# A change to a kernel

A Trainium2 kernel in raw Bass. Each change is traced through the code before it is run; then its result is given, and at the end why.

## The inputs

From the reference program:

~~~python
D_MODEL = 1024
BATCH = 1
SEQ = 2048
DEPTH = 1
CTX_LEN = 256
GRID_W = 64
D_MIX = D_MODEL
D_MLSTM = D_MIX // 2
D_HYENA = D_MIX - D_MLSTM
MLSTM_HEADS = 4
MLSTM_HEAD_DIM = D_MLSTM // MLSTM_HEADS
MLSTM_CHUNK = 64
N_GATES = 4 * MLSTM_HEADS
SHORT_CONV = 3
HYENA_ORDER = 2
FILTER_BANDS = 8
FILTER_EMB = 1 + 2 * FILTER_BANDS
FILTER_HIDDEN = 64
DECAY_TARGET = 1e-2
FAST_DECAY_PCT = 0.3
SLOW_DECAY_PCT = 1.5
MIN_DECAY = math.log(DECAY_TARGET) / SLOW_DECAY_PCT
MAX_DECAY = math.log(DECAY_TARGET) / FAST_DECAY_PCT
RMS_EPS = 1e-6
SPLIT_SIZES = [2 * D_MLSTM, D_MLSTM, D_MLSTM, D_MLSTM, N_GATES, (HYENA_ORDER + 1) * D_HYENA, D_HYENA]
D_IN = sum(SPLIT_SIZES)
kernel_name = "hybrid_mlstm_hyena_prefix_dit"
~~~

The reference program's inputs, by name, type and shape:

~~~text
x: float32 [1, 2048, 1024]
c: float32 [1, 1024]
ctx: float32 [1, 256, 1024]
c_ctx: float32 [1024]
w_mod: float32 [1, 1024, 3072]
b_mod: float32 [1, 3072]
pre_gain: float32 [1, 1024]
post_gain: float32 [1, 1024]
w_in: float32 [1, 1024, 4624]
b_gates: float32 [1, 16]
conv_qk_w: float32 [1, 3, 1024]
conv_qk_b: float32 [1, 1024]
mh_gain: float32 [1, 512]
hy_conv_w: float32 [1, 3, 1536]
hy_conv_b: float32 [1, 1536]
filt_w1: float32 [1, 17, 64]
filt_b1: float32 [1, 64]
filt_freq: float32 [1, 2, 64]
filt_w2: float32 [1, 64, 64]
filt_b2: float32 [1, 64]
filt_w3: float32 [1, 64, 1024]
filt_bias: float32 [1, 2, 512]
w_out: float32 [1, 1024, 1024]
~~~

## The kernel

This version passes the check below. Parts that the changes do not touch are left out, as marked.

~~~python
from collections import namedtuple
from contextlib import ExitStack
import math
import numpy as np
import concourse.bass as bass
from concourse import mybir
from concourse.alu_op_type import AluOpType as ALU
ACT = mybir.ActivationFunctionType
AX = mybir.AxisListType
F32 = mybir.dt.float32
F32R = mybir.dt.float32r
P = 128
D = 1024
KD = D // P
T_LAT, T_CTX = 2048, 256
T_ALL = T_CTX + T_LAT
NT_CTX, NT_LAT = T_CTX // P, T_LAT // P
# ... lines 18 to 21 left out
CH = 512
EPS = 1e-6
SLOT = 256
N_SLOTS = 18
TILE = 512
HID = 64
HALF_T = T_LAT // 2
# ... lines 29 to 32 left out
N2 = 16
# ... lines 34 to 36 left out
NQ = K1 // 4
def sem_maker(nc, ctx):
    return lambda name: ctx.enter_context(nc.semaphore(name))
def mem_makers(nc, ctx):
    sb = lambda name, shape, dt=F32: ctx.enter_context(nc.sbuf_tensor(name, shape, dt))
    ps = lambda name, shape, dt=F32: ctx.enter_context(nc.psum_tensor(name, shape, dt))
# ... lines 43 to 45 left out
def wait_count(engine, sem, g, per, const):
    if not isinstance(g, int):
        engine.wait_ge(sem, g * per + const)
    elif per * g + const > 0:
        engine.wait_ge(sem, per * g + const)
# ... lines 51 to 74 left out
def project(nc, d, s, svec, hidden):
    with ExitStack() as ctx:
        sb, ps = mem_makers(nc, ctx)
        sem = sem_maker(nc, ctx)
# ... lines 79 to 82 left out
        stage = sb("stage", [P, 3, KD, SLOT])
# ... lines 84 to 92 left out
        feats = second[0:2 * 17, 0:HALF_T]
# ... lines 94 to 111 left out
        ones = spare[:, 0:P]
# ... lines 113 to 122 left out
        rows = [work[:, 0:D], work[:, D:2 * D]] + \
            [stage[:, 2, :, :].rearrange("p k n -> p (k n)")[:, i * D:(i + 1) * D] for i in range(2)]
        bank = [ps(f"bank{i}", [P, TILE]) for i in range(8)]
# ... lines 126 to 459 left out
        def _(act):
            act.wait_ge(small_loaded, 16 * 6)
            act.activation(svec[:, :, :], cvec[:, :, :], ACT.Silu).then_inc(svec_ready, 1)
            def square(j):
                act.wait_ge(x_loaded[row_of(j)], 16 * rows_before(j))
                act.activation(h_lo[:, :, bass.ts(j, P)], rows[row_of(j)].rearrange("p (k t) -> p k t", k=KD),
                               ACT.Square, accum_out=sumsq[:, j:j + 1]).then_inc(ssq_ready, 1)
# ... lines 467 to 589 left out
            def sines(layer):
                for j in range(2):
                    cut = slice(j * TILE, (j + 1) * TILE)
# ... lines 593 to 611 left out
        def _(pool):
            def root(j):
                pool.wait_ge(ssq_ready, j + 1)
                pool.tensor_tensor(rstd[:, j:j + 1], sumsq[:, j:j + 1], power[:, 1:2], ALU.add)\
                    .then_inc(eps_added, 1)
                pool.wait_ge(eps_added, j + 1)
                pool.tensor_tensor(rstd[:, j:j + 1], rstd[:, j:j + 1], power[:, 0:1], ALU.pow)\
                    .then_inc(rstd_ready, 1)
            def low(j):
# ... lines 621 to 640 left out
        def _(dve):
# ... lines 642 to 694 left out
            for n in range(K_TILES + 1):
# ... lines 696 to 699 left out
                if n:
                    m, _, width = k_tile(n - 1)
# ... lines 702 to 716 left out
            def scan_rows():
                row = lambda t, dr, back=False: t[:, dr, ::-1] if back else t[:, dr, :]
# ... lines 719 to 765 left out
            def finish_gate():
                dve.wait_ge(bias_in, 32)
                for c in range(2):
                    cut = slice(c * TILE, (c + 1) * TILE)
# ... lines 770 to 795 left out
            def reduced(layer):
                if layer == 0:
                    dve.wait_ge(cols_out, 16)
                for step in range(6):
                    for j in range(2):
                        cut = slice(j * TILE, (j + 1) * TILE)
# ... lines 802 to 825 left out
def mixer(nc, d, s, out):
    with ExitStack() as ctx:
        sb, ps = mem_makers(nc, ctx)
        sem = sem_maker(nc, ctx)
# ... lines 830 to 866 left out
        root = sb("root_o", [P, 2])
# ... lines 868 to 923 left out
        squared = sem("squared_o")
# ... lines 925 to 941 left out
        def _(sp):
# ... lines 943 to 969 left out
            def load_rows(n):
                b, t = n % 2, lat(n)
                for dr in range(2):
                    src = s["rows"][dr].rearrange("(h c) t -> c h t", h=HEADS)
# ... lines 974 to 1034 left out
        def _(pool):
# ... lines 1036 to 1099 left out
        def _(pe):
# ... lines 1101 to 1143 left out
            def out_part(ks):
                for c in range(2):
                    o, cut = acc[c][:, :], slice(c * TILE, (c + 1) * TILE)
# ... lines 1147 to 1200 left out
        def _(act):
            act.wait_ge(cols_in, 16)
            def weigh_forward(c):
# ... lines 1204 to 1206 left out
                for hd in range(HEADS):
                    ins = act.activation(kw[:, c % 2, 0, hd, :], psK[c % 2][:, hd, :], ACT.Copy,
                                         scale=column(0, 1, c, hd))
# ... lines 1210 to 1266 left out
            def high_hyena(n):
# ... lines 1268 to 1270 left out
                act.copy(y_hi[:, HEADS:KD, :], yh[:, n % 2]).then_inc(yh_hi, 1)
            def high_mlstm(n):
# ... lines 1273 to 1275 left out
                act.copy(y_hi[:, 0:HEADS, :], psY[:, :, :]).then_inc(ym_hi, 1)
# ... lines 1277 to 1296 left out
        def _(dve):
# ... lines 1298 to 1319 left out
            def low_wo(k):
                dve.wait_ge(wo_high, k + 1)
                dve.scalar_tensor_tensor(w_lo[:, k, :], stage_w[:, k, :], gains[:, k:k + 1],
                                         w_hi[:, k, :].bitcast(F32), ALU.mult, ALU.subtract).then_inc(wo_low_m, 1)
# ... lines 1324 to 1343 left out
            def heads_out(n):
# ... lines 1345 to 1352 left out
                dve.scalar_tensor_tensor(dn, size, -1.0, floor, ALU.mult, ALU.max).then_inc(den_step, 1)
# ... lines 1354 to 1358 left out
                dve.tensor_tensor(h.rearrange("p (a b) v -> p a b v", a=2), psN[:, 0, :, :, 0:DH],
                                  dn[:, 0].unsqueeze(3).to_broadcast([P, 2, 2, DH]), ALU.mult).then_inc(h_step, 1)
# ... lines 1361 to 1365 left out
            def products(n):
                dve.wait_ge(s_ready, n + 1)
                dve.wait_ge(e_ready, 2 * n + 2)
                if n:
                    dve.wait_ge(num_ready, n)
                for dr in range(2):
                    ins = dve.tensor_tensor(pm[:, dr], psS[:, :, :], E[:, dr], ALU.mult)
                ins.then_inc(p_ready, 1)
# ... lines 1374 to 1389 left out
            def gate_out(n):
# ... lines 1391 to 1395 left out
                for c in range(2):
                    cut = slice(c * TILE, (c + 1) * TILE)
                    dve.wait_ge(squared, 2 * n + c + 1)
                    dve.tensor_tensor(z[:, b, cut], acc[c][:, :], gate[:, cut], ALU.mult).then_inc(z_ready, 1)
# ... lines 1400 to 1421 left out
                    gate_out(n - 2)
                if n >= 2:
                    residual(n - 2)
GROUPS = CH // P
# ... lines 1426 to 1473 stand in the diff
    places, free, counts = {}, dict(earlier), {"act": 0, "dve": 0}
    for i, tile in enumerate(tiles):
        e, bank = taker(tile), (start + i) % BANKS
        counts[e] += 1
# ... lines 1478 to 1501 stand in the diff
        total = sb("total", [P, P])
        H = sb("H", [P, 2, NQ, P])
        spectrum = sb("spectrum", [P, NQ, P])
        xin = sb("xin", [P, T_LAT])
        x2 = sb("x2", [P, T_LAT])
        zh = sb("zh", [P, T_LAT])
        nat = sb("nat", [P, N2, P])
        x1 = sb("x1", [P, N2, P])
        B = sb("B", [P, NQ, 8, N2])
# ... lines 1511 to 1521 stand in the diff
        const_set = sem("const_set_h")
        group_in = sem("group_in")
# ... lines 1524 to 1531 stand in the diff
        f_scaled = sem("f_scaled")
        f_ready = sem("f_ready")
        gated = sem("gated_h")
        y_out = sem("y_out_h")
        block = ctx.enter_context(nc.Block())
# ... lines 1537 to 1543 stand in the diff
            else:
                wait_count(engine, summed, g, len(GROUP), len(PROLOGUE) + place(g, tile).nth)
            return place(g, tile).bank
        def wait_taken(engine, g, tile, groups_ago=0):
            if tile[0] == "P":
                at = IN_PROLOGUE[tile]
                engine.wait_ge(taken[at.taken_by], at.count)
                return
            at = IN_GROUP[tile] if groups_ago else place(g, tile)
            e = at.taken_by
            wait_count(engine, taken[e], g, TAKEN[e], FIRST[e] + at.count - groups_ago * TAKEN[e])
        def wait_all_taken(engine, g, u, stage, tiles):
            for t in (tiles - 2, tiles - 1):
                wait_taken(engine, g, (u, stage, t))
        def wait_bank(g, tile):
            at = place(g, tile)
            if at.before:
                e, n = at.before
                if tile[0] == "P":
                    nc.tensor.wait_ge(taken[e], n)
                else:
                    wait_count(nc.tensor, taken[e], g, TAKEN[e], FIRST[e] + n)
            return at.bank
# ... lines 1567 to 1573 stand in the diff
                sp.dma_start(xin[:, :], s["hy"][block_row]).then_inc(x_in, 16)
            def load_gates(g):
                sp.dma_start(x2[:, :], s["hy"][g + 2 * GROUPS]).then_inc(gates_in, 16)
                sp.dma_start(zh[:, :], s["zh"][g]).then_inc(gates_in, 16)
            load_group(0)
            sp.dma_start(ident[:, :], d["ident"]).then_inc(start_in, 16)
# ... lines 1580 to 1586 stand in the diff
            load_gates(0)
            def spread_spectrum(g, u):
                for t in range(Q_TILES):
                    wait_taken(sp, g, (u, "f_inner", t))
                    for part in range(2):
                        src = spectrum[part * HALF_P:(part + 1) * HALF_P, 4 * t:4 * t + 4, :]
                        for half in range(2):
# ... lines 1594 to 1628 stand in the diff
                dst = by_k1[wait_bank(g, tile)]
                for i in range(2):
                    mm = pe.matmul(dst[:, i, :, :].rearrange("p a q -> p (a q)"), src[:, 2 * t + i, :], outer[:, :],
                                   start=True, stop=True)
                mm.then_inc(summed, 1)
            def turn_x(g, u):
                for t in range(F_TILES):
                    dst = by_four[wait_bank(g, (u, "turn", t))]
                    for i in range(4):
                        mm = pe.transpose(dst[:, i, :], xin[:, 4 * t + i:T_LAT:N2], ident[:, :])
                    mm.then_inc(summed, 1)
            def to_rows(g, tile, src, t):
                dst = by_four[wait_bank(g, tile)]
# ... lines 1642 to 1686 stand in the diff
                            wait_taken(pe, g, (0, "back", t // 2))
                        elif isinstance(g, int) and g == 0:
                            wait_taken(pe, g, ("P", "turn", t // 2))
                        else:
                            wait_taken(pe, g, (1, "turn", t // 2), 1)
                    outer_tile(g, (o, "x_outer", t), nat, t)
                if more:
                    wait_count(pe, x_in, g, 32, 32 + 16 * o)
                    turn_x(g, o)
                wait_all_taken(pe, g, o, "x_outer", S_TILES)
# ... lines 1697 to 1727 stand in the diff
                        for r in range(2):
                            dst = by_four[wait_bank(g, (o, "back_rows", 2 * t + r))]
                            for i in range(4):
                                mm = pe.transpose(dst[0:K1, i, :], Bi[:, N2 * r + 4 * t + i, :, :].rearrange("c q j -> c (q j)"),
                                                  ident[:, :])
                            mm.then_inc(summed, 1)
                    if t:
                        n2 = 4 * (t - 1)
                        wait_taken(pe, g, (o, "back_rows", 2 * t - 1))
                        dst = by_four[wait_bank(g, (o, "back", t - 1))]
# ... lines 1738 to 1741 left out
                                               start=(r == 0), stop=(r == 1))
                        else:
                            for i in range(4):
                                for r in range(2):
# ... lines 1746 to 1760 stand in the diff
        def _(act):
# ... lines 1762 to 1776 stand in the diff
                    take(g, (u, "turn", t), dst[:, 4 * t:4 * t + 4])
# ... lines 1778 to 1817 stand in the diff
                src = by_four[wait_filled(dve, g, tile)]
                dve.tensor_copy(dst, src).then_inc(taken["dve"], 1)
            def take_outer(g, u, stage, dst):
                for t in range(1, S_TILES, 2):
                    src = by_k1[wait_filled(dve, g, (u, stage, t))]
                    dve.tensor_copy(outer_view(dst, t), src).then_inc(taken["dve"], 1)
# ... lines 1824 to 1888 stand in the diff
                    for t in (F_TILES - 2, F_TILES - 1):
                        wait_taken(dve, g, (0, "turn", t))
                for t in range(F_TILES):
                    tile = by_four[wait_filled(dve, g, (o, "back", t))]
                    if o:
                        y = x2[:, :].rearrange("p (t n) -> p n t", n=N2)[:, 4 * t:4 * t + 4, :]
                        ins = dve.tensor_tensor(y, tile, y, ALU.mult)
# ... lines 1896 to 1910 stand in the diff
        "hy": (3 * GROUPS, P, T_LAT),
        "ozh": (2, NT_LAT, P, CH), "zh": (GROUPS, P, T_LAT), "rows": (2, HEADS * NT, P), "small": (2, 4, HEADS * NT),
        "gate": (1, D), "cols": (P, 6 * HC),
        "y": (NT_LAT, P, GROUPS, P),
    }
    s = {k: nc.dram_tensor(f"s_{k}", v, F32).ap() for k, v in scratch.items()}
    with ExitStack() as ctx:
        svec = ctx.enter_context(nc.sbuf_tensor("svec", [P, KD, 2], F32))
        with nc.sbuf_tensor("hidden", [P, HALF_T], F32) as hidden:
# ... lines 1920 to 1926 left out
def dft_tables():
# ... lines 1928 to 1931 left out
    fwd = np.zeros((NQ, 4, 2, N2, 4, 2, N2))
    inv = np.zeros((NQ, 4, 2, N2, 4, 2, N2))
    for q in range(NQ):
        for j in range(4):
            a = -2 * np.pi * (n2[:, None] * (NQ * j + q + 0.5) / N + n2[:, None] * k2 / N2)
            c, z = np.cos(a), np.sin(a)
            fwd[q, j, 0, :, j, 0, :], fwd[q, j, 1, :, j, 0, :] = c, -z
            fwd[q, j, 0, :, j, 1, :], fwd[q, j, 1, :, j, 1, :] = z, c
# ... lines 1940 to 1953 stand in the diff
    f = np.float32
    pos = np.arange(T_LAT, dtype=f)
    bands = np.arange(1, 9, dtype=f)
    ang = f(2.0 * math.pi / T_LAT) * pos[:, None] * bands[None, :]
    feats = np.concatenate([(pos / f(T_LAT))[:, None], np.sin(ang), np.cos(ang)], -1).astype(f)
    lo, hi = math.log(1e-2) / 1.5, math.log(1e-2) / 0.3
    rates = np.abs(np.linspace(lo, hi, CH, dtype=f))
# ... lines 1961 to 1967 stand in the diff
    out[:w.shape[0], :w.shape[1]] = w
    out[w.shape[0]:, w.shape[1]:] = w
    return out
def lay_out(a):
# ... lines 1972 to 1980 left out
    for kind in range(4):
        at = slice(32 * kind, 32 * kind + HEADS)
        w_gate[:, :, at] = g[:, kind * HEADS:(kind + 1) * HEADS].reshape(KD, P, HEADS).transpose(1, 0, 2)
        gbias[at, 0] = a["b_gates"][0, kind * HEADS:(kind + 1) * HEADS]
    wm = a["w_mod"][0].reshape(KD, P, 3 * D // SLOT, SLOT).transpose(2, 1, 0, 3)
# ... lines 1986 to 1995 stand in the diff
    before = row[:, None] <= row[None, :]
    far = np.float32(1e30)
    out = {
# ... lines 1999 to 2026 left out
~~~

## The check

Each version is built for the chip and then run in the instruction-level simulator with its race detector on. The run must end, and the outputs must be finite and agree with the reference within bounds. A version can fail by a data race, a semaphore race, a deadlock, NaN or inf, wrong values, a read of memory that it has not written, or a refusal by the build. The simulator fills memory that was never written with NaN and refuses most reads of bytes that still belong to an earlier tile. The race detector takes semaphore waits and drains, with what follows from them, as order. Queue order serves between TensorE's matmuls and transposes, except in the row-tile case below; on another engine it does not order a compute instruction's write after an earlier compute instruction's read, whatever the distance. It also counts as data races, when nothing orders them, two engines on one PSUM bank and 32-partition quadrant, reads included; two matmuls from different row tiles of one tiling mode into one bank and quadrant; and two Pool instructions in which different Q7 cores both read or both write the same 16 partitions, the cores being counted from each operand's start partition. A wait on an engine's compute instruction covers its earlier compute instructions. Most reads of SBUF or PSUM bytes last written under another tensor's name are refused, padding included.

## Change 1, to the kernel above

~~~diff
--- before.py
+++ after.py
@@ -1426,48 +1426,60 @@
 S_TILES = N2 // 2
 Q_TILES = NQ // 4
 F_TILES = N2 // 4
+W_TILES = N2 // 2
 HALF_P = P // 2
-NORM_AFTER = 2
+NORM_AFTER = 4
 BANKS = 8
-def filter_start(u):
-    return [(u, "in_time", t) for t in range(F_TILES)]
+def inner_pairs(u, norm):
+    tiles = []
+    for t in range(Q_TILES):
+        tiles += [(u, "inverse", t)] if u != "P" else []
+        tiles += [(u, "f_inner", t)]
+        tiles += [(u, "norm", norm)] if norm is not None and t == NORM_AFTER else []
+    return tiles
 def filter_outer_tiles(u):
     return [(u, "f_outer", t) for t in range(S_TILES)]
-def filter_inner_tiles(u):
+def inner_and_outer(o):
     tiles = []
-    for t in range(Q_TILES + 1):
-        tiles += [(u, "f_rows", t)] if t < Q_TILES else []
-        tiles += [(u, "f_inner", t - 1)] if t else []
+    for t in range(Q_TILES):
+        tiles += [(o, "x_inner", t)]
+        tiles += filter_outer_tiles(o)[S_TILES * t // (Q_TILES - 1):S_TILES * (t + 1) // (Q_TILES - 1)]
     return tiles
+def in_time_tiles(u):
+    return [(u, "in_time", t) for t in range(W_TILES)]
+def filter_rows_tiles(u):
+    return [(u, "f_rows", t) for t in range(Q_TILES)]
 def prologue_tiles():
     turn = [("P", "turn", t) for t in range(F_TILES)]
-    return filter_start("P") + turn + [("P", "norm", 0)] + filter_outer_tiles("P") + filter_inner_tiles("P")
-def unit_tiles(o, more):
+    start = in_time_tiles("P") + turn + [("P", "norm", 0)] + filter_outer_tiles("P") + [("P", "norm", 1)]
+    return start + filter_rows_tiles("P") + inner_pairs("P", None)
+def unit_tiles(o, ahead):
+    more = ahead or o == 0
     tiles = [(o, "x_outer", t) for t in range(S_TILES)]
     tiles += [(o, "turn", t) for t in range(F_TILES)] if more else []
     tiles += [(o, "x_rows", t) for t in range(Q_TILES)]
-    tiles += filter_start(o) if more else []
-    for t in range(Q_TILES + 1):
-        tiles += [(o, "x_inner", t)] if t < Q_TILES else []
-        tiles += [(o, "inverse", t - 1)] if t else []
-        tiles += [(o, "norm", 0)] if more and t == NORM_AFTER else []
-    tiles += filter_outer_tiles(o) if more else []
+    if more:
+        tiles += inner_and_outer(o) + filter_rows_tiles(o)
+        tiles += in_time_tiles(o) if ahead and o == 0 else []
+        tiles += inner_pairs(o, 0 if ahead else None)
+    else:
+        tiles += [(o, "x_inner", t) for t in range(Q_TILES)]
+        tiles += [(o, "inverse", t) for t in range(Q_TILES)]
     for t in range(F_TILES + 1):
         tiles += [(o, "back_rows", 2 * t + r) for r in range(2)] if t < F_TILES else []
         tiles += [(o, "back", t - 1)] if t else []
-    return tiles + (filter_inner_tiles(o) if more else [])
+    return tiles
 def taker(tile):
     _, stage, t = tile
-    if stage in ("in_time", "x_inner", "back", "f_inner"):
+    if stage in ("in_time", "x_inner", "back"):
         return "dve"
-    if stage in ("x_outer", "f_outer", "turn", "x_rows") and t % 2:
+    if stage in ("x_outer", "turn", "x_rows", "f_inner") and t % 2:
         return "dve"
     return "act"
 Place = namedtuple("Place", "nth bank taken_by count before")
 PROLOGUE = prologue_tiles()
 GROUP = unit_tiles(0, True) + unit_tiles(1, True)
-TAIL = unit_tiles(0, True) + unit_tiles(1, False)
-POSITIONS = -(-len(GROUP) // BANKS) * BANKS
+TAIL = unit_tiles(0, False) + unit_tiles(1, False)
 TAKEN = {e: sum(taker(tile) == e for tile in GROUP) for e in ("act", "dve")}
 FIRST = {e: sum(taker(tile) == e for tile in PROLOGUE) for e in ("act", "dve")}
 def placed(tiles, start, earlier):
@@ -1478,24 +1490,27 @@
         places[tile] = Place(i + 1, bank, e, counts[e], free.get(bank))
         free[bank] = (e, counts[e])
     return places, {bank: (e, n - counts[e]) for bank, (e, n) in free.items()}
-IN_PROLOGUE, LEFT = placed(PROLOGUE, len(GROUP) - len(PROLOGUE), {})
-IN_GROUP, LEFT_BY_GROUP = placed(GROUP, 0, LEFT)
-IN_TAIL, _ = placed(TAIL, 0, LEFT)
-assert LEFT == LEFT_BY_GROUP
+IN_PROLOGUE, LEFT = placed(PROLOGUE, -len(PROLOGUE), {})
+IN_FIRST, LEFT_BY_GROUP = placed(GROUP, 0, LEFT)
+IN_GROUP, _ = placed(GROUP, 0, LEFT_BY_GROUP)
+IN_TAIL, _ = placed(TAIL, 0, LEFT_BY_GROUP)
 def hyena(nc, d, s, hidden):
     with ExitStack() as ctx:
         sb, ps = mem_makers(nc, ctx)
         sem = sem_maker(nc, ctx)
-        tables = sb("tables", [P, 3, NQ, P])
+        tables = sb("tables", [P, 2, NQ, P])
         outer = sb("outer", [P, 2 * K1])
         back = sb("back", [K1, 2, P])
         ident = sb("ident_h", [P, P])
         ones = sb("ones_h", [P, P])
         guard = sb("guard_h", [P, 1])
-        w3 = sb("w3", [P, 2, 2, P])
+        layer = sb("layer", [P, 2, HALF_T], F32R)
+        w3 = sb("w3", [P, 2 * P])
+        w3_hi = sb("w3_hi", [P, 2 * P], F32R)
+        w3_lo = sb("w3_lo", [P, 2 * P], F32R)
         fb = sb("fb", [P, 2, P])
         window = sb("window", [P, N2, P])
-        f = sb("f", [P, N2, P])
+        f = sb("f", [P, 2, N2, P])
         Bf = sb("Bf", [P, NQ, 8, N2])
         A2f = sb("A2f", [P, NQ, P])
         sums = sb("sums", [P, P])
@@ -1511,11 +1526,14 @@
         Bi = B[:, :, :, :].rearrange("p q a n -> p (q a n)").rearrange("p (m q j) -> p m q j", q=NQ, j=4)
         A2 = sb("A2", [P, NQ, P])
         Ai = sb("Ai", [K1, 2, N2, P])
-        prod = sb("prod", [P, 2, 2, 4, P])
-        sqr = Bf[:, :, :, :].rearrange("p q a n -> p (q a n)")[:, 0:N2 * P].rearrange("p (n c) -> p n c", n=N2)
+        prod = sb("prod", [P, NQ, P])
+        crossed = hidden[:, :].rearrange("p (b q c) -> p b q c", b=2, q=4)
+        def squares_in(buffer):
+            return buffer[:, :, :, :].rearrange("p q a n -> p (q a n)")[:, 0:N2 * P].rearrange("p (n c) -> p n c", n=N2)
         bank = [ps(f"bank_h{i}", [P, TILE]) for i in range(BANKS)]
         by_four = [b[:, :].rearrange("p (b n) -> p b n", b=4) for b in bank]
         by_k1 = [b[:, 0:4 * K1].rearrange("p (b a q) -> p b a q", b=2, a=8) for b in bank]
+        by_order = [b[:, :].rearrange("p (n o c) -> p n o c", n=2, o=2) for b in bank]
         start_in = sem("start_in")
         filter_in = sem("filter_in")
         const_in = sem("const_in_h")
@@ -1524,8 +1542,13 @@
         x_in = sem("x_in")
         gates_in = sem("gates_in")
         spread_in = [sem(f"spread_in{t}") for t in range(Q_TILES)]
+        layer_hi = sem("layer_hi")
+        layer_lo = sem("layer_lo")
+        w3_high = sem("w3_high")
+        w3_low = sem("w3_low")
         summed = sem("tile_summed")
         taken = {"act": sem("taken_act"), "dve": sem("taken_dve")}
+        added = sem("prod_added")
         squared = sem("squared")
         n2_summed = sem("n2_summed")
         scale_ready = sem("scale_ready")
@@ -1537,7 +1560,9 @@
         def place(g, tile):
             if tile[0] == "P":
                 return IN_PROLOGUE[tile]
-            return IN_TAIL[tile] if isinstance(g, int) and g == GROUPS - 1 else IN_GROUP[tile]
+            if not isinstance(g, int):
+                return IN_GROUP[tile]
+            return IN_FIRST[tile] if g == 0 else IN_TAIL[tile]
         def wait_filled(engine, g, tile):
             if tile[0] == "P":
                 engine.wait_ge(summed, IN_PROLOGUE[tile].nth)
@@ -1567,7 +1592,7 @@
         @block.sync
         def _(sp):
             def load_group(g):
-                sp.dma_start(w3[:, :, :, :], d["fw3"][g]).then_inc(group_in, 16)
+                sp.dma_start(w3[:, :], d["fw3"][g]).then_inc(group_in, 16)
                 sp.dma_start(window[:, :, :], d["window"][g]).then_inc(group_in, 16)
                 sp.dma_start(fb[P // 2:P // 2 + 1, :, :], d["fbias"][g]).then_inc(group_in, 16)
             def load_x(block_row):
@@ -1580,7 +1605,7 @@
             load_x(0)
             sp.dma_start(outer[:, :], d["outer"].rearrange("p a k -> p (a k)")).then_inc(start_in, 16)
             sp.dma_start(tables[:, 0, :, :], d["tables"][:, 0]).then_inc(filter_in, 16)
-            for dst, src in ((tables[:, 1:3, :, :], d["tables"][:, 1:3]), (back[:, :, :], d["back"])):
+            for dst, src in ((tables[:, 1, :, :], d["tables"][:, 1]), (back[:, :, :], d["back"])):
                 sp.dma_start(dst, src).then_inc(const_in, 16)
             wait_filled(sp, 0, ("P", "turn", F_TILES - 1))
             load_x(GROUPS)
@@ -1594,35 +1619,45 @@
                             sp.dma_start(H[half * HALF_P:(half + 1) * HALF_P, part, 4 * t:4 * t + 4, :], src)\
                               .then_inc(spread_in[t], 16)
             spread_spectrum(0, "P")
-            def body(g, last):
-                if not last:
+            def body(g, ahead):
+                if ahead:
                     wait_filled(sp, g, (0, "turn", F_TILES - 1))
                     load_x(g + 1)
                     wait_count(sp, f_ready, g, 2, 2)
                     load_group(g + 1)
                 spread_spectrum(g, 0)
-                if not last:
+                if ahead:
                     wait_filled(sp, g, (1, "turn", F_TILES - 1))
                     load_x(g + (GROUPS + 1))
+                    spread_spectrum(g, 1)
                 wait_taken(sp, g, (1, "back", F_TILES - 1))
                 sp.dma_start(s["y"][:, :, g, :].rearrange("c p t -> p c t"),
                              x2[:, :].rearrange("p (c t) -> p c t", t=P)).then_inc(y_out, 16)
-                if not last:
-                    spread_spectrum(g, 1)
                 wait_count(sp, y_out, g, 16, 16)
-                if not last:
+                if ahead:
                     load_gates(g + 1)
-            body(0, False)
+            body(0, True)
             with sp.Fori(1, GROUPS - 1) as g:
-                body(g, False)
-            body(GROUPS - 1, True)
+                body(g, True)
+            body(GROUPS - 1, False)
         @block.gpsimd
         def _(pool):
             pool.memset(ones[:, :], 1.0).then_inc(const_set, 1)
             pool.memset(guard[:, :], EPS).then_inc(const_set, 1)
-            with pool.Fori(0, GROUPS) as g:
-                pool.wait_ge(gates_in, 32 * g + 32)
+            def add_crossed(g, o):
+                for t in range(Q_TILES):
+                    wait_taken(pool, g, (o, "x_inner", t))
+                    cut = prod[:, 4 * t:4 * t + 4, :]
+                    pool.tensor_tensor(cut, cut, crossed[:, t % 2], ALU.add).then_inc(added, 1)
+            def body(g):
+                add_crossed(g, 0)
+                wait_count(pool, gates_in, g, 32, 32)
                 pool.tensor_tensor(x2[:, :], x2[:, :], zh[:, :], ALU.mult).then_inc(gated, 1)
+                add_crossed(g, 1)
+            body(0)
+            with pool.Fori(1, GROUPS - 1) as g:
+                body(g)
+            body(GROUPS - 1)
         @block.tensor
         def _(pe):
             def outer_tile(g, tile, src, t):
@@ -1642,45 +1677,55 @@
                 for i in range(4):
                     mm = pe.transpose(dst[:, i, :], src[:, 4 * t + i, :, :].rearrange("p a n -> p (a n)"), ident[:, :])
                 mm.then_inc(summed, 1)
-            def in_time(g, u, o):
-                for t in range(F_TILES):
-                    dst = by_four[wait_bank(g, (u, "in_time", t))]
-                    for i in range(2):
-                        mm = pe.matmul(dst[:, 2 * i:2 * i + 2, :], hidden[:, 2 * t + i:HALF_T:N2 // 2],
-                                       w3[:, o, :, :].rearrange("k e c -> k (e c)"), start=True, stop=True)
+            def in_time(g, u):
+                for t in range(W_TILES):
+                    dst = bank[wait_bank(g, (u, "in_time", t))]
+                    cut = slice(t * P, (t + 1) * P)
+                    for e in range(2):
+                        to = dst[:, e * 2 * P:(e + 1) * 2 * P]
+                        pe.matmul(to, layer[:, e, cut], w3_hi[:, :], start=True, stop=False)
+                        mm = pe.matmul(to, layer[:, e, cut], w3_lo[:, :], start=False, stop=True)
                     mm.then_inc(summed, 1)
-            def norm(g, u, unit):
+            def norm(g, u, order, unit):
                 wait_count(pe, n2_summed, g, 2, unit + 1)
-                pe.matmul(bank[wait_bank(g, (u, "norm", 0))][:, 0:P], ones[:, :], sums[:, :],
+                pe.matmul(bank[wait_bank(g, (u, "norm", order))][:, 0:P], ones[:, :], sums[:, :],
                           start=True, stop=True).then_inc(summed, 1)
-            def filter_outer(g, u, unit):
-                wait_count(pe, f_ready, g, 2, unit + 1)
-                for t in range(S_TILES):
-                    outer_tile(g, (u, "f_outer", t), f, t)
-            def filter_inner(g, u):
+            def filter_rows(g, u):
                 wait_all_taken(pe, g, u, "f_outer", S_TILES)
-                for t in range(Q_TILES + 1):
-                    if t < Q_TILES:
-                        to_rows(g, (u, "f_rows", t), Bf, t)
-                    if t:
-                        wait_taken(pe, g, (u, "f_rows", t - 1))
-                        dst = by_four[wait_bank(g, (u, "f_inner", t - 1))]
-                        for i in range(4):
-                            q = 4 * (t - 1) + i
-                            mm = pe.matmul(dst[:, i, :], tables[:, 0, q, :], A2f[:, q, :], start=True, stop=True)
-                        mm.then_inc(summed, 1)
+                for t in range(Q_TILES):
+                    to_rows(g, (u, "f_rows", t), Bf, t)
+            def inner_tile(g, u, stage, rows, src, t):
+                wait_taken(pe, g, (u, rows, t))
+                dst = by_four[wait_bank(g, (u, stage, t))]
+                for i in range(4):
+                    mm = pe.matmul(dst[:, i, :], tables[:, 0, 4 * t + i, :], src[:, 4 * t + i, :], start=True, stop=True)
+                mm.then_inc(summed, 1)
             pe.wait_ge(const_set, 2)
-            pe.wait_ge(group_in, 48)
-            in_time(0, "P", 0)
+            pe.wait_ge(layer_lo, 2)
+            pe.wait_ge(w3_low, 1)
+            in_time(0, "P")
             pe.wait_ge(start_in, 32)
             pe.wait_ge(x_in, 16)
             turn_x(0, "P")
-            norm(0, "P", 0)
-            filter_outer(0, "P", 0)
+            norm(0, "P", 0, 0)
+            pe.wait_ge(f_ready, 1)
+            for t in range(S_TILES):
+                outer_tile(0, ("P", "f_outer", t), f[:, 0], t)
+            norm(0, "P", 1, 1)
+            filter_rows(0, "P")
             pe.wait_ge(filter_in, 16)
-            filter_inner(0, "P")
+            for t in range(Q_TILES):
+                inner_tile(0, "P", "f_inner", "f_rows", A2f, t)
             pe.wait_ge(const_in, 32)
-            def unit(g, o, more):
+            def inverse(g, o, t):
+                wait_count(pe, added, g, 2 * Q_TILES, o * Q_TILES + t + 1)
+                dst = by_four[wait_bank(g, (o, "inverse", t))]
+                for i in range(4):
+                    q = 4 * t + i
+                    mm = pe.matmul(dst[:, i, :], prod[:, q, :], tables[:, 1, q, :], start=True, stop=True)
+                mm.then_inc(summed, 1)
+            def unit(g, o, ahead):
+                more = ahead or o == 0
                 for t in range(S_TILES):
                     if t % 2 == 0:
                         if o:
@@ -1697,31 +1742,27 @@
                 for t in range(Q_TILES):
                     to_rows(g, (o, "x_rows", t), B, t)
                 if more:
-                    wait_count(pe, group_in, g, 48, 48 + 48 * o)
-                    in_time(g, o, 1 - o)
-                def inverse(t):
-                    wait_taken(pe, g, (o, "x_inner", t))
-                    dst = by_four[wait_bank(g, (o, "inverse", t))]
-                    for i in range(4):
-                        q = 4 * t + i
-                        for part in range(2):
-                            mm = pe.matmul(dst[:, i, :], prod[:, t % 2, part, i, :], tables[:, 1 + part, q, :],
-                                           start=(part == 0), stop=(part == 1))
-                    mm.then_inc(summed, 1)
-                for t in range(Q_TILES):
-                    wait_taken(pe, g, (o, "x_rows", t))
-                    dst = by_four[wait_bank(g, (o, "x_inner", t))]
-                    for i in range(4):
-                        mm = pe.matmul(dst[:, i, :], tables[:, 0, 4 * t + i, :], A2[:, 4 * t + i, :],
-                                       start=True, stop=True)
-                    mm.then_inc(summed, 1)
-                    if t:
-                        inverse(t - 1)
-                    if more and t == NORM_AFTER:
-                        norm(g, o, o + 1)
-                inverse(Q_TILES - 1)
-                if more:
-                    filter_outer(g, o, o + 1)
+                    for _, stage, t in inner_and_outer(o):
+                        if stage == "x_inner":
+                            inner_tile(g, o, "x_inner", "x_rows", A2, t)
+                        else:
+                            if t == 0:
+                                wait_count(pe, f_ready, g, 2, o + 2)
+                            outer_tile(g, (o, "f_outer", t), f[:, 1 - o], t)
+                    filter_rows(g, o)
+                    if ahead and o == 0:
+                        wait_count(pe, w3_low, g, 1, 2)
+                        in_time(g, o)
+                    for t in range(Q_TILES):
+                        inverse(g, o, t)
+                        inner_tile(g, o, "f_inner", "f_rows", A2f, t)
+                        if ahead and t == NORM_AFTER:
+                            norm(g, o, 0, o + 2)
+                else:
+                    for t in range(Q_TILES):
+                        inner_tile(g, o, "x_inner", "x_rows", A2, t)
+                    for t in range(Q_TILES):
+                        inverse(g, o, t)
                 wait_taken(pe, g, (o, "inverse", Q_TILES - 1))
                 for t in range(F_TILES + 1):
                     if t < F_TILES:
@@ -1746,15 +1787,13 @@
                                     mm = pe.matmul(dst[:, i, :], Ai[:, r, n2 + i, :], back[:, r, :],
                                                    start=(r == 0), stop=(r == 1))
                         mm.then_inc(summed, 1)
-                if more:
-                    filter_inner(g, o)
-            def body(g, last):
-                unit(g, 0, True)
-                unit(g, 1, not last)
-            body(0, False)
+            def body(g, ahead):
+                unit(g, 0, ahead)
+                unit(g, 1, ahead)
+            body(0, True)
             with pe.Fori(1, GROUPS - 1) as g:
-                body(g, False)
-            body(GROUPS - 1, True)
+                body(g, True)
+            body(GROUPS - 1, False)
         def outer_view(dst, t):
             return dst[:, :, :, 2 * t:2 * t + 2].rearrange("p q a n -> p n a q")
         @block.scalar
@@ -1762,15 +1801,18 @@
             def take(g, tile, dst, rows=P):
                 src = by_four[wait_filled(act, g, tile)]
                 act.copy(dst, src[0:rows]).then_inc(taken["act"], 1)
-            def take_outer(g, u, stage, dst):
-                for t in range(0, S_TILES, 2):
+            def take_outer(g, u, stage, dst, step):
+                for t in range(0, S_TILES, step):
                     src = by_k1[wait_filled(act, g, (u, stage, t))]
                     act.copy(outer_view(dst, t), src).then_inc(taken["act"], 1)
-            def square(g, u):
-                wait_taken(act, g, (u, "in_time", F_TILES - 1))
-                act.activation(sqr, f[:, :, :], ACT.Square).then_inc(squared, 1)
-            def root(g, u):
-                src = bank[wait_filled(act, g, (u, "norm", 0))]
+            def high_w3(g, loads):
+                wait_count(act, group_in, g, 48, 48 * loads)
+                act.copy(w3_hi[:, :], w3[:, :]).then_inc(w3_high, 1)
+            def square(g, u, order, buffer):
+                wait_taken(act, g, ("P" if u == "P" else 0, "in_time", W_TILES - 1))
+                act.activation(squares_in(buffer), f[:, order], ACT.Square).then_inc(squared, 1)
+            def root(g, u, order):
+                src = bank[wait_filled(act, g, (u, "norm", order))]
                 act.activation(total[:, :], src[:, 0:P], ACT.Sqrt, bias=guard[:, 0:1]).then_inc(taken["act"], 1)
             def take_turned(g, u, dst):
                 for t in range(0, F_TILES, 2):
@@ -1778,40 +1820,57 @@
             def take_filter_rows(g, u):
                 for t in range(Q_TILES):
                     take(g, (u, "f_rows", t), A2f[:, 4 * t:4 * t + 4])
+            def take_spectrum(g, u, t):
+                if t % 2 == 0:
+                    take(g, (u, "f_inner", t), spectrum[:, 4 * t:4 * t + 4, :])
+            for e in range(2):
+                high = slice(e * HALF_P, (e + 1) * HALF_P)
+                act.copy(layer[high, e, :], hidden[high, :]).then_inc(layer_hi, 1)
+            high_w3(0, 1)
             act.wait_ge(const_set, 2)
-            square(0, "P")
+            square(0, "P", 0, Bf)
             take_turned(0, "P", nat)
-            root(0, "P")
-            take_outer(0, "P", "f_outer", Bf)
+            square(0, "P", 1, B)
+            root(0, "P", 0)
+            take_outer(0, "P", "f_outer", Bf, 1)
+            root(0, "P", 1)
             take_filter_rows(0, "P")
-            def unit(g, o, more):
-                take_outer(g, o, "x_outer", B)
+            for t in range(Q_TILES):
+                take_spectrum(0, "P", t)
+            def take_inverse(g, o, t):
+                src = by_four[wait_filled(act, g, (o, "inverse", t))]
+                act.copy(Bi[:, :, 4 * t:4 * t + 4, :],
+                         src.rearrange("p q (m j) -> p m q j", j=4)).then_inc(taken["act"], 1)
+            def unit(g, o, ahead):
+                more = ahead or o == 0
+                take_outer(g, o, "x_outer", B, 2)
                 if more:
                     take_turned(g, o, nat if o else x1)
                 for t in range(0, Q_TILES, 2):
                     take(g, (o, "x_rows", t), A2[:, 4 * t:4 * t + 4])
                 if more:
-                    square(g, o)
+                    take_outer(g, o, "f_outer", Bf, 1)
+                    if ahead and o == 0:
+                        high_w3(g, 2)
+                    take_filter_rows(g, o)
+                if ahead:
+                    square(g, o, o, Bf)
                 for t in range(Q_TILES):
-                    src = by_four[wait_filled(act, g, (o, "inverse", t))]
-                    act.copy(Bi[:, :, 4 * t:4 * t + 4, :],
-                             src.rearrange("p q (m j) -> p m q j", j=4)).then_inc(taken["act"], 1)
-                    if more and t == NORM_AFTER - 1:
-                        root(g, o)
-                if more:
-                    take_outer(g, o, "f_outer", Bf)
+                    take_inverse(g, o, t)
+                    if more:
+                        take_spectrum(g, o, t)
+                    if ahead and t == NORM_AFTER:
+                        root(g, o, 0)
                 for t in range(F_TILES):
                     for r in range(2):
                         take(g, (o, "back_rows", 2 * t + r), Ai[:, r, 4 * t:4 * t + 4, :], K1)
-                if more:
-                    take_filter_rows(g, o)
-            def body(g, last):
-                unit(g, 0, True)
-                unit(g, 1, not last)
-            body(0, False)
+            def body(g, ahead):
+                unit(g, 0, ahead)
+                unit(g, 1, ahead)
+            body(0, True)
             with act.Fori(1, GROUPS - 1) as g:
-                body(g, False)
-            body(GROUPS - 1, True)
+                body(g, True)
+            body(GROUPS - 1, False)
         @block.vector
         def _(dve):
             def take(g, tile, dst):
@@ -1824,65 +1883,85 @@
             def take_turned(g, u, dst):
                 for t in range(1, F_TILES, 2):
                     take(g, (u, "turn", t), dst[:, 4 * t:4 * t + 4])
+            def low_w3(g, loads):
+                wait_count(dve, w3_high, g, 1, loads)
+                dve.tensor_tensor(w3_lo[:, :], w3[:, :], w3_hi[:, :].bitcast(F32), ALU.subtract).then_inc(w3_low, 1)
             def weigh(g, u, loads):
                 wait_count(dve, group_in, g, 48, 48 * loads)
-                for t in range(F_TILES):
-                    src = by_four[wait_filled(dve, g, (u, "in_time", t))]
-                    dve.tensor_tensor(f[:, 4 * t:4 * t + 4, :], src, window[:, 4 * t:4 * t + 4, :],
+                for t in range(W_TILES):
+                    src = by_order[wait_filled(dve, g, (u, "in_time", t))]
+                    at = slice(2 * t, 2 * t + 2)
+                    dve.tensor_tensor(f[:, :, at, :].rearrange("p o n c -> p n o c"), src,
+                                      window[:, at, :].unsqueeze(2).to_broadcast([P, 2, 2, P]),
                                       ALU.mult).then_inc(taken["dve"], 1)
-            def sum_squares(g, unit):
+            def sum_squares(g, unit, buffer):
                 wait_count(dve, squared, g, 2, unit + 1)
-                dve.tensor_reduce(sums[:, :], sqr.rearrange("p n c -> p c n"), AX.X, ALU.add).then_inc(n2_summed, 1)
-            def invert(g, u):
-                wait_taken(dve, g, (u, "norm", 0))
+                dve.tensor_reduce(sums[:, :], squares_in(buffer).rearrange("p n c -> p c n"), AX.X, ALU.add)\
+                   .then_inc(n2_summed, 1)
+            def invert(g, u, order):
+                wait_taken(dve, g, (u, "norm", order))
                 dve.reciprocal(total[:, :], total[:, :]).then_inc(scale_ready, 1)
-            def scale(g, unit, half):
-                if half == 0:
-                    wait_count(dve, scale_ready, g, 2, unit + 1)
-                cut = slice(half * N2 // 2, (half + 1) * N2 // 2)
-                ins = dve.tensor_tensor(f[:, cut, :], f[:, cut, :],
-                                        total[:, :].unsqueeze(1).to_broadcast([P, N2 // 2, P]), ALU.mult)
-                if half == 0:
-                    ins.then_inc(f_scaled, 1)
-            def add_bias(g, unit, o):
+            def scale(g, order, unit):
+                wait_count(dve, scale_ready, g, 2, unit + 1)
+                for half in range(2):
+                    cut = f[:, order, half * N2 // 2:(half + 1) * N2 // 2, :]
+                    ins = dve.tensor_tensor(cut, cut, total[:, :].unsqueeze(1).to_broadcast([P, N2 // 2, P]), ALU.mult)
+                    if half == 0:
+                        ins.then_inc(f_scaled, 1)
                 wait_count(dve, f_scaled, g, 2, unit + 1)
-                dve.tensor_tensor(f[P // 2:P // 2 + 1, 0, :], f[P // 2:P // 2 + 1, 0, :],
-                                  fb[P // 2:P // 2 + 1, o, :], ALU.add).then_inc(f_ready, 1)
-            def take_spectrum(g, u):
-                for t in range(Q_TILES):
-                    take(g, (u, "f_inner", t), spectrum[:, 4 * t:4 * t + 4, :])
+                row = f[P // 2:P // 2 + 1, order, 0, :]
+                dve.tensor_tensor(row, row, fb[P // 2:P // 2 + 1, order, :], ALU.add).then_inc(f_ready, 1)
+            def take_spectrum(g, u, t):
+                take(g, (u, "f_inner", t), spectrum[:, 4 * t:4 * t + 4, :])
+            dve.wait_ge(layer_hi, 2)
+            for e in range(2):
+                high, low = (slice(h * HALF_P, (h + 1) * HALF_P) for h in (e, 1 - e))
+                dve.tensor_tensor(layer[low, e, :], hidden[high, :], layer[high, e, :].bitcast(F32), ALU.subtract)\
+                   .then_inc(layer_lo, 1)
+            low_w3(0, 1)
             weigh(0, "P", 1)
             take_turned(0, "P", nat)
-            sum_squares(0, 0)
-            invert(0, "P")
+            sum_squares(0, 0, Bf)
+            invert(0, "P", 0)
             scale(0, 0, 0)
-            scale(0, 0, 1)
-            add_bias(0, 0, 0)
-            take_outer(0, "P", "f_outer", Bf)
-            take_spectrum(0, "P")
-            def unit(g, o, more):
+            sum_squares(0, 1, B)
+            invert(0, "P", 1)
+            scale(0, 1, 1)
+            for t in range(1, Q_TILES, 2):
+                take_spectrum(0, "P", t)
+            def products(g, o, t):
+                wait_count(dve, spread_in[t], g, 2 * 64, 64 * (o + 1))
+                if t >= 2:
+                    wait_count(dve, added, g, 2 * Q_TILES, o * Q_TILES + t - 1)
+                src, at = by_four[wait_filled(dve, g, (o, "x_inner", t))], slice(4 * t, 4 * t + 4)
+                re, im = slice(0, HALF_P), slice(HALF_P, P)
+                dve.tensor_tensor(prod[:, at, :], src, H[:, 0, at, :], ALU.mult)
+                dve.tensor_tensor(crossed[im, t % 2], src[re], H[re, 1, at, :], ALU.mult)
+                dve.scalar_tensor_tensor(crossed[re, t % 2], src[im], -1.0, H[im, 1, at, :], ALU.mult, ALU.mult)\
+                   .then_inc(taken["dve"], 1)
+            def unit(g, o, ahead):
+                more = ahead or o == 0
                 take_outer(g, o, "x_outer", B)
                 if more:
                     take_turned(g, o, nat if o else x1)
                 for t in range(1, Q_TILES, 2):
                     take(g, (o, "x_rows", t), A2[:, 4 * t:4 * t + 4])
+                for t in range(Q_TILES):
+                    products(g, o, t)
+                if ahead:
+                    if o == 0:
+                        low_w3(g, 2)
+                        weigh(g, 0, 2)
+                    sum_squares(g, o + 2, Bf)
                 if more:
-                    weigh(g, o, 1 + o)
-                for t in range(Q_TILES):
-                    wait_count(dve, spread_in[t], g, 2 * 64, 64 * (o + 1))
-                    tile = by_four[wait_filled(dve, g, (o, "x_inner", t))]
-                    for part in range(2):
-                        ins = dve.tensor_tensor(prod[:, t % 2, part], tile, H[:, part, 4 * t:4 * t + 4, :], ALU.mult)
-                    ins.then_inc(taken["dve"], 1)
-                    if more and t == NORM_AFTER - 1:
-                        sum_squares(g, o + 1)
-                    if more and t == Q_TILES - 3:
-                        invert(g, o)
-                    if more and t >= Q_TILES - 2:
-                        scale(g, o + 1, t - (Q_TILES - 2))
+                    take_spectrum(g, o, 1)
+                    take_spectrum(g, o, 3)
+                if ahead:
+                    invert(g, o, 0)
                 if more:
-                    add_bias(g, o + 1, 1 - o)
-                    take_outer(g, o, "f_outer", Bf)
+                    take_spectrum(g, o, 5)
+                if ahead:
+                    scale(g, o, o + 2)
                 if o:
                     wait_count(dve, gated, g, 1, 1)
                 else:
@@ -1896,15 +1975,13 @@
                     else:
                         ins = dve.tensor_tensor(nat[:, 4 * t:4 * t + 4, :], tile, x1[:, 4 * t:4 * t + 4, :], ALU.mult)
                     ins.then_inc(taken["dve"], 1)
-                if more:
-                    take_spectrum(g, o)
-            def body(g, last):
-                unit(g, 0, True)
-                unit(g, 1, not last)
-            body(0, False)
+            def body(g, ahead):
+                unit(g, 0, ahead)
+                unit(g, 1, ahead)
+            body(0, True)
             with dve.Fori(1, GROUPS - 1) as g:
-                body(g, False)
-            body(GROUPS - 1, True)
+                body(g, True)
+            body(GROUPS - 1, False)
 def build(nc, d, out, stages=("project", "hyena", "output")):
     scratch = {
         "gates": (P, T_ALL), "k": (NT, P, HEADS, P), "q": (NT_LAT, P, HEADS, P), "v": (NT, P, CH),
@@ -1940,14 +2017,12 @@
             c, z = c.T, -z.T
             inv[q, j, 0, :, j, 0, :], inv[q, j, 1, :, j, 0, :] = c, -z
             inv[q, j, 0, :, j, 1, :], inv[q, j, 1, :, j, 1, :] = z, c
-    turned = np.empty_like(inv)
-    turned[:, :, 0], turned[:, :, 1] = inv[:, :, 1], -inv[:, :, 0]
     fwd = fwd.transpose(0, 2, 1, 3, 5, 4, 6).reshape(NQ, P, P)
-    inv, turned = [a.transpose(0, 2, 1, 3, 5, 6, 4).reshape(NQ, P, P) for a in (inv, turned)]
+    inv = inv.transpose(0, 2, 1, 3, 5, 6, 4).reshape(NQ, P, P)
     ang = 2 * np.pi * np.outer(k1 + 0.5, n1 + N1 // 3) / N1
     back = np.stack([np.cos(ang), -np.sin(ang)], 1) * (2.0 / N)
     back = back.reshape(4, NQ, 2, P).transpose(1, 0, 2, 3).reshape(K1, 2, P)
-    tables = np.stack([fwd, inv, turned], 0).transpose(2, 0, 1, 3)
+    tables = np.stack([fwd, inv], 0).transpose(2, 0, 1, 3)
     f = lambda a: np.ascontiguousarray(a.astype(np.float32))
     return f(outer), f(tables), f(back)
 def filter_tables():
@@ -1961,7 +2036,7 @@
     offset = np.abs(pos - T_LAT // 2) / f(T_LAT / 2)
     window = np.exp(-offset[:, None] * rates).astype(f)
     window = window.reshape(P, N2, 4, P).transpose(2, 0, 1, 3)
-    feats = feats.T.reshape(17, P, N2 // 2, 2).transpose(3, 0, 1, 2).reshape(2 * 17, T_LAT // 2)
+    feats = feats.T.reshape(17, P, N2 // 2, 2).transpose(3, 0, 2, 1).reshape(2 * 17, T_LAT // 2)
     return np.ascontiguousarray(feats), np.ascontiguousarray(window)
 def two_blocks(w):
     out = np.zeros((2 * w.shape[0], 2 * w.shape[1]), np.float32)
@@ -1986,10 +2061,8 @@
     taps = np.concatenate([a["conv_qk_w"][0][:, CH:], a["conv_qk_w"][0][:, :CH], a["hy_conv_w"][0]], 1)
     bias = np.concatenate([a["conv_qk_b"][0][CH:], a["conv_qk_b"][0][:CH], a["hy_conv_b"][0]])
     coef = np.concatenate([taps, bias[None]], 0).reshape(4, 20, P).transpose(2, 1, 0)
-    w3 = np.zeros((GROUPS, 2, HID, 2, 2, P), np.float32)
-    for e in range(2):
-        w3[:, e, :, :, e] = a["filt_w3"][0].reshape(HID, 2, GROUPS, P).transpose(2, 0, 1, 3)
-    w3 = w3.reshape(GROUPS, P, 2, 2, P)
+    w3 = a["filt_w3"][0].reshape(HID, 2, GROUPS, P).transpose(2, 0, 1, 3).reshape(GROUPS, HID, 2 * P)
+    w3 = np.concatenate([w3, w3], 1)
     outer, tables, back = dft_tables()
     feats, window = filter_tables()
     row = np.arange(P)
~~~

### Trace

1. Hunks, in order.
- Tile lists: `W_TILES` = 8, `NORM_AFTER` = 4, new orders for `PROLOGUE`, `GROUP`, `TAIL`; `f_inner` alternates act/dve; `f_outer` goes wholly to act.
- Placement: `IN_FIRST` for g = 0, `IN_GROUP` and `IN_TAIL` start from `LEFT_BY_GROUP`; the assert is removed.
- Buffers: `tables` shrinks; new `layer`, `w3_hi`, `w3_lo` (F32R); `f` doubles; `prod` becomes [P, NQ, P]; `crossed` is a view of `hidden`; `by_order`.
- Semaphores: `layer_hi`, `layer_lo`, `w3_high`, `w3_low`, `added`.
- SP: `spread_spectrum(g, 1)` moves before the y store.
- Pool: new `add_crossed`.
- PE: F32R `in_time`, single-matmul `inverse`, new unit order.
- ACT: `layer` high halves, `high_w3`, two prologue squares.
- DVE: `layer` low halves, `low_w3`, `weigh` for both orders, new `products`.
- Host: `turned` dropped, `feats` and `w3` relaid.

2. Sizes. `K1` is left out. DVE takes `f_inner` 1, 3, 5 per unit, which matches the odd t of `range(Q_TILES)` for Q_TILES = 6; so NQ = 24 and K1 = 96, consistent with `n1 + N1 // 3`. `by_k1` needs 384 columns of 512.

3. Bank places. Prologue: 8 + 4 + 1 + 8 + 1 + 6 + 6 = 34 tiles, the last in bank 7. Unit 0 ahead: 8 + 4 + 6 + 14 + 6 + 8 + 13 + 12 = 71; unit 1: 63; `GROUP` = 134. Each group starts at bank 0. What a group leaves depends only on its own last eight tiles, so `LEFT_BY_GROUP` serves g = 1, 2 and the tail. The `f_outer` slices `8*t//5` give [0:1], [1:3], [3:4], [4:6], [6:8], [8:9], all eight tiles once.

4. `layer`, high halves. `act.copy(layer[high, e, :], hidden[high, :])` writes partitions 0–63 of e = 0 and 64–127 of e = 1, with input and output on the same partitions. `layer_hi` reaches 2 and `dve.wait_ge(layer_hi, 2)` follows. The ordering of `hidden` against `project` lies in lines left out.

5. `layer`, low halves. Is the operand set legal on VectorE? For e = 0, `high` = 0:64 and `low` = 64:128: `dve.tensor_tensor(layer[low, e, :], hidden[high, :], layer[high, e, :].bitcast(F32), ALU.subtract)` has both SBUF inputs at partition 0 and the output at 64. For e = 1 both inputs start at 64. The Trainium skill, "VectorE: DVE Perf Modes", has the back end refuse the instruction when the SBUF inputs start on different partitions, and names the same case as the hang risk; here they agree, and its model lists a differing output quadrant only as holding the instruction. PE waits `layer_lo` 2 before reading all 128 partitions of both halves, every byte written under `layer`.

6. `in_time`. Per bank, e = 0 writes columns 0–255 with start, then accumulates; e = 1 starts on 256–511 only after the first pair is issued. The Trainium skill, "PSUM — Partial Sum Buffer", says the start clears bits, not data, and matmuls complete in order, so the first sum survives. Contraction over [hi; lo] with duplicated `w3` yields the full product; `by_order` (n o c) matches e·256 + o·128 + c, and `feats` now orders columns (t, p).

7. `w3` reload. SP: `wait_count(sp, f_ready, g, 2, 2)` then `load_group(g + 1)`. At g = 0 the value 2 is `scale(0, 1, 1)`, after `low_w3`, `weigh` and both `fb` reads on DVE; ACT's read is covered through `w3_high`. At g = 1 the value 4 is `scale(0, 1, 3)`. `high_w3(g, 2)` overwrites `w3_hi` after `wait_filled` of later PE tiles, which covers the earlier `in_time`. `low_w3` follows DVE's own `wait_filled` calls likewise.

8. `crossed` over `hidden`. First write in `products(0, 0, 0)`. ACT's reads of `hidden` are covered by `layer_hi`. DVE's own reads are covered through `layer_lo` → PE → `summed` → `wait_filled`. Slot t % 2 for t ≥ 2 waits `added` ≥ 12g + 6o + t − 1, the add of t − 2. For t = 0, 1 the previous unit's adds 4, 5 were awaited by PE in `inverse`, which precedes this `x_inner` tile. Bytes stay under the name `hidden`.

9. `products` operands. `crossed[im] = src[re] * H[re, 1]`, `crossed[re] = -src[im] * H[im, 1]`: one PSUM input, one SBUF input, same start partition. The sum gives (re·Hr − im·Hi, im·Hr + re·Hi), which `turned` formerly produced. The increment on the third instruction covers the other two. `prod` rewritten after PE's earlier `inverse`: covered by `wait_filled`.

10. Pool `add_crossed`. All three operands start at partition 0, so each core keeps its own 16 partitions; consecutive adds touch different `prod` columns. `inverse` waits `added` ≥ 12g + 6o + t + 1: g = 3, o = 1, t = 5 needs 48, and Pool issues 4·12 = 48.

11. Squares. Prologue `square(0, "P", 1, B)` waits on `taken["dve"]` again, writes fresh `B`. `sum_squares(0, 1, B)` overwrites `sums`, read by PE `norm` 0: covered by `invert`'s wait on `root`. `root(0, "P", 1)` overwrites `total`: PE waited `f_ready` 1 before `norm` 1. `Bf` overwritten by `take_outer` after the DVE reduce: via `n2_summed`, `norm`, `summed`. In a unit, `square` into `Bf` follows `take_filter_rows`, whose fills cover PE's reads and, through `wait_all_taken`, ACT's own writes. For o = 1 the wait names tile (0, "in_time", 7), already reached.

12. `f` reuse. `weigh` in unit 0 overwrites `f[:, 1]`, read by that unit's `f_outer`; `in_time` is later on PE, so `wait_filled` closes it. `f_ready` need 2g + o + 2: g = 3, o = 0 needs 8, total 2 + 3·2 = 8. `scale`'s second half is covered by the bias add's increment.

13. `H` and `spectrum`. `spread_spectrum(g, u)` overwrites `H` after `f_inner` t is taken. PE's `inverse` t precedes `f_inner` t and waits `added`, which waits `products` t, so the `H` columns t are free. ACT's or DVE's write to `spectrum` t follows the earlier spread's reads: `products` t waited `spread_in[t]`, then the same chain. `spread_in` counts: g = 3, o = 1 needs 512, with eight spreads of 64.

14. Deadlock? PE `norm` after pair 4 needs `sum_squares`, which DVE issues before `take_spectrum(g, o, 1)`. In the 13-tile run, tile 11 (`inverse` 5) reuses the bank of `f_inner` 1, taken by then; `square` needs `weigh`, which needs `in_time`. ACT order: inverse t, even spectrum, `root` after t = 4, matching the list. `weigh` waits `group_in`, and SP needs only turns and `f_ready`, all earlier. Tail `wait_count` uses counts from `IN_TAIL` over g·`TAKEN`, consistent. Pool waits `gates_in` for g + 1, which SP issues after the y store of g.

15. `B` shared by `Bi`. `take_inverse` writes after PE's `x_rows` reads, through `wait_filled`. The prologue reduce of `B` precedes `x_outer` through `norm` 1.

16. Space per partition in KiB: tables 24, outer 0.75, back 1, ident/ones 1, layer 8, w3 ×3 3, fb 1, window 8, f 16, Bf 12, A2f 12, sums/total 1, H 24, spectrum 12, xin/x2/zh 24, nat/x1 16, B 12, A2 12, Ai 16, prod 12, hidden 4: about 219.8. That is 219.75 × 1024 = 225,024 bytes, plus `guard` 4 and `svec` 64, 225,092. The old total: tables +12,288, layer −8,192, w3 −1,024, f −8,192, prod −4,096 gives 215,876, which built, so the 208 KiB figure of the skill's "SBUF — State Buffer" (212,992) is not the binding one at K1 = 96. The active 229,376 leaves 4,284 bytes.

17. Weighing. No unordered access and no wait cycle was found. The open risk is space: 225,092 bytes against a limit known only to lie between 215,876 and 229,376, with `K1` inferred. The riskiest new access is the `crossed` rewrite, closed by `wait_count(dve, added, g, 2 * Q_TILES, o * Q_TILES + t - 1)`. The forecast is a pass, with a build refusal next.

Verdict before the run: it passes the check (chance of passing: 62 in 100).

### Result

The version passed the check.

## Why change 1 passed

A near version failed with a data race:

~~~text
PsumBankConflict: PSUM bank conflict (core 0): PE WRITE(bank_h6) and the earlier PE WRITE(bank_h6) both use PSUM bank 6, partitions 0-31, and nothing orders them: the earlier instruction is PE instruction #4104 and engine PE is only synchronized with PE instructions through #4102. PSUM collision: two Tensor Engine matmuls from different row tiles (stationary operands at SBUF partitions 0 and 64, tiling mode 64x128) write the same PSUM bank quadrant (partitions 0-127 and 0-127) without ordering. The PE array runs different row tiles of one tiling mode concurrently; on trn2 this is NRT error 1004 (PSUM_COLLISION) at 4 or more fp32 columns per matmul and silently wrong sums at 1-2 columns.
[cut]
~~~

From that version to this one:

~~~diff
--- before.py
+++ after.py
@@ -1683,7 +1683,7 @@
                     cut = slice(t * P, (t + 1) * P)
                     for e in range(2):
-                        to, high = dst[:, e * 2 * P:(e + 1) * 2 * P], slice(e * HALF_P, (e + 1) * HALF_P)
+                        to = dst[:, e * 2 * P:(e + 1) * 2 * P]
                         pe.matmul(to, layer[:, e, cut], w3_hi[:, :], start=True, stop=False)
-                        mm = pe.matmul(to, layer[high, e, cut], w3_lo[high, :], start=False, stop=True)
+                        mm = pe.matmul(to, layer[:, e, cut], w3_lo[:, :], start=False, stop=True)
                     mm.then_inc(summed, 1)
             def norm(g, u, order, unit):
~~~

The change holds at `in_time`, where both halves `e` write one PSUM bank, `dst[:, e * 2 * P:(e + 1) * 2 * P]`, with no wait between them. All four matmuls of a tile take `layer[:, e, cut]` over 128 partitions, so none is a row tile, and queue order serves.

The near version narrowed the last matmul of each half to `layer[high, e, cut]` and `w3_lo[high, :]`: partitions 0–63 for e = 0, 64–127 for e = 1. The message reports "stationary operands at SBUF partitions 0 and 64, tiling mode 64x128" on `bank_h6`, so these two are likely the pair. With `K1` taken as 96, the prologue's 34 tiles start in bank −34 mod 8 = 6, the first `in_time` tile. The message has PE synchronized only through #4102, short of #4104, and only the e = 1 matmul increments `summed`.

The rule stands in the message and in the Trainium skill, "PSUM — Partial Sum Buffer": different row tiles of one tiling mode may not write one bank and quadrant together, whatever the columns. The two agree.

`pe.matmul(to, layer[:, e, cut], w3_lo[:, :], start=False, stop=True)` avoids this, and its extra rows are written: `pe.wait_ge(layer_lo, 2)` and `pe.wait_ge(w3_low, 1)` precede it. The simulator pass settles nothing about the chip (not run).

The trace in hindsight. Steps 5 and 6 decided it: `layer` is written on all 128 partitions, and each group starts after the previous pair. Step 6 cited in-order matmul completion without noting that it suffices here because no operand is a row tile, and step 17 ranked the `crossed` rewrite riskiest instead.

Step 17's "No unordered access" and step 14 are borne out by the run. Step 16's "outer 0.75" and totals recount: 219.75 KiB, 225,092 bytes, old 215,876.



The space doubt is settled: the version built. Steps 2, 3, 8, 10, 14 and 16 rested on the inferred `K1` = 96; step 4 rested on left-out lines for `hidden`.

To carry over. When several matmuls write one PSUM bank with no wait between them, list the start partition and height of each stationary operand. Full-height operands are ordered by the queue, while two 64-row slices at partitions 0 and 64 in one tiling mode, writing one bank and quadrant, are not, even on disjoint columns.
